# A change to a kernel

A Trainium2 kernel in Tile for eight cores. Each change is traced through the code before it is run; then its result is given, and at the end why.

## The inputs

From the reference program:

~~~python
D_MODEL = 1024
BATCH = 1
SEQ = 1024
DEPTH = 1
CONV_CH = D_MODEL // 2
CONV_K = 3
N_HEADS = 8
HEAD_DIM = (D_MODEL // 2) // N_HEADS
N_KV_HEADS = 2
GQA = N_HEADS // N_KV_HEADS
N_BRANCH = 3
CMP_BLOCK = 32
CMP_STRIDE = 16
CMP_HIDDEN = 256
SEL_BLOCK = 64
SEL_TOP = 16
WINDOW = 512
Q_BLOCK = 128
D_FF = ((8 * D_MODEL // 3 + 255) // 256) * 256
NORM_EPS = 1e-6
kernel_name = "hymba_conv_nsa_alibi_block"
_drawn_inputs = setup_float32
def setup_float32(seed: int = 0) -> dict:
    key = jax.random.key(0)
    ks = jax.random.split(key, 20)
    nrm = jax.random.normal
    d_in = sum(_proj_sizes())
    f = jnp.float32
    return {
        "x": nrm(ks[0], (BATCH, SEQ, D_MODEL), f),
        "norm1_g": 1.0 + 0.1 * nrm(ks[1], (DEPTH, D_MODEL), f),
        "w_in": nrm(ks[2], (DEPTH, D_MODEL, d_in), f) * D_MODEL ** -0.5,
        "conv_w": nrm(ks[3], (DEPTH, CONV_K, CONV_CH), f) * CONV_K ** -0.5,
        "k_cmp_pos": 0.1 * nrm(ks[4], (DEPTH, CMP_BLOCK, HEAD_DIM), f),
        "k_cmp_w1": nrm(ks[5], (DEPTH, CMP_BLOCK * HEAD_DIM, CMP_HIDDEN), f) * (CMP_BLOCK * HEAD_DIM) ** -0.5,
        "k_cmp_w2": nrm(ks[6], (DEPTH, CMP_HIDDEN, HEAD_DIM), f) * CMP_HIDDEN ** -0.5,
        "v_cmp_pos": 0.1 * nrm(ks[7], (DEPTH, CMP_BLOCK, HEAD_DIM), f),
        "v_cmp_w1": nrm(ks[8], (DEPTH, CMP_BLOCK * HEAD_DIM, CMP_HIDDEN), f) * (CMP_BLOCK * HEAD_DIM) ** -0.5,
        "v_cmp_w2": nrm(ks[9], (DEPTH, CMP_HIDDEN, HEAD_DIM), f) * CMP_HIDDEN ** -0.5,
        "gn_conv_g": 1.0 + 0.1 * nrm(ks[10], (DEPTH, CONV_CH), f),
        "gn_nsa_g": 1.0 + 0.1 * nrm(ks[11], (DEPTH, N_HEADS * HEAD_DIM), f),
        "w_out": nrm(ks[12], (DEPTH, CONV_CH + N_HEADS * HEAD_DIM, D_MODEL), f) * (CONV_CH + N_HEADS * HEAD_DIM) ** -0.5,
        "norm2_g": 1.0 + 0.1 * nrm(ks[13], (DEPTH, D_MODEL), f),
        "w_gate": nrm(ks[14], (DEPTH, D_MODEL, D_FF), f) * D_MODEL ** -0.5,
        "w_up": nrm(ks[15], (DEPTH, D_MODEL, D_FF), f) * D_MODEL ** -0.5,
        "w_down": nrm(ks[16], (DEPTH, D_FF, D_MODEL), f) * D_FF ** -0.5,
        "norm_f_g": 1.0 + 0.1 * nrm(ks[17], (D_MODEL,), f),
    }
def setup_float32(seed=0):
    import zlib
    import numpy as np
    out = dict(_drawn_inputs(seed))
    spreads = {}
    factors = {'k_cmp_pos': 8.0}
    for name, (base, spread) in spreads.items():
        noise = np.random.default_rng([zlib.crc32(name.encode()), seed]).standard_normal(out[name].shape)
        drawn = base * np.exp(spread * noise) if base else spread * noise
        out[name] = __import__('jax').numpy.asarray(drawn.astype(out[name].dtype))
    for name, factor in factors.items():
        out[name] = (out[name] * factor).astype(out[name].dtype)
    return out
def setup_inputs():
    return {k: jnp.asarray(v).astype(jnp.bfloat16) for k, v in setup_float32(0).items()}
~~~

## The kernel

This version passes the check below.

~~~python
import numpy as np
import ml_dtypes
import concourse.bass as bass
from concourse import mybir
from concourse.libnrt import PhysicalAddress
from concourse.masks import make_identity
from concourse.replica_groups import get_dma_mask_from_physical, logical_to_physical_core_id
AF = mybir.ActivationFunctionType
ALU = mybir.AluOpType
AX = mybir.AxisListType
BF = mybir.dt.bfloat16
F32 = mybir.dt.float32
GROUPS = [list(range(8))]
NEG = -1e30
GC = 0.7978845608028654
EPS = 1e-6
def input_shard_spec():
    return {
        "k_cmp_w1": (None, None, ("core_a", "core_b", "hbm")),
        "v_cmp_w1": (None, None, ("core_a", "core_b", "hbm")),
        "w_gate": (None, None, "hbm"),
        "w_up": (None, None, "hbm"),
        "w_down": (None, "hbm", None),
    }
def _to(arm, r):
    base = arm.logical - arm.logical % 8
    phys = logical_to_physical_core_id(base + r, arm.node_id_4)
    mask = get_dma_mask_from_physical(arm.pa.phys, phys)
    return dict(pid=PhysicalAddress.from_phys(phys).pnc, routing_id=arm.pa.rid, dma_engine_mask=mask)
def _landed(arm, senders):
    base = arm.logical - arm.logical % 8
    to = logical_to_physical_core_id(base + arm.logical % 8, arm.node_id_4)
    return sum(bin(get_dma_mask_from_physical(logical_to_physical_core_id(base + r, arm.node_id_4), to)).count("1")
               for r in senders)
def _tables():
    j = np.arange(1024)
    kc = np.stack([np.ones(1024), 32.0 * (j // 32), j % 32, np.ones(1024), np.ones(1024)])
    qc = np.zeros((8, 4, 1024))
    for h in range(8):
        s = 2.0 ** -(h + 1)
        qc[h] = np.stack([np.full(1024, s), np.full(1024, s), -s * 32.0 * (j // 32), -s * (j % 32)])
    ce = 16 * np.arange(63) + 31
    kcc = np.stack([np.ones(63), 32.0 * (ce // 32), ce % 32, np.ones(63), np.ones(63)])
    a = np.arange(128)
    mu = np.where(a[None, :] > a[:, None], NEG, 0.0)
    mw = np.where(a[None, :] <= a[:, None], NEG, 0.0)
    t = np.arange(1024)
    mc = np.where(ce[None, :] > t[:, None], NEG, 0.0)
    mcq = mc.reshape(8, 128, 63).transpose(1, 0, 2).reshape(128, 504)
    masks = np.concatenate([mu, mu.T, mw, mw.T, mcq], axis=1)
    hm = np.ones((8, 2))
    hm[0] = 0.0
    c = lambda v: np.ascontiguousarray(v).astype(ml_dtypes.bfloat16)
    return c(kc), c(qc), c(kcc), c(masks), c(mc.T), np.ascontiguousarray(hm).astype(np.float32)
def kernel(tc, ins, outs):
    nc = tc.nc
    out = outs[0]
    kc_np, qc_np, kcc_np, masks_np, mct_np, hm_np = _tables()
    t_kc = nc.inline_tensor(kc_np, name="t_kc")
    t_qc = nc.inline_tensor(qc_np, name="t_qc")
    t_kcc = nc.inline_tensor(kcc_np, name="t_kcc")
    t_masks = nc.inline_tensor(masks_np, name="t_masks")
    t_mct = nc.inline_tensor(mct_np, name="t_mct")
    t_hm = nc.inline_tensor(hm_np, name="t_hm")
    w_in = ins["w_in"][0].rearrange("(k p) c -> p k c", p=128)
    w_out = ins["w_out"][0].rearrange("(k p) c -> p k c", p=128)
    w_gate = ins["w_gate"][0].rearrange("(k p) c -> p k c", p=128)
    w_up = ins["w_up"][0].rearrange("(k p) c -> p k c", p=128)
    w_down = ins["w_down"][0].rearrange("(k p) c -> p k c", p=128)
    with tc.sbuf_pool(name="sb", bufs=1) as sb, tc.sbuf_pool(name="wk", bufs=2) as wk, \
            tc.psum_pool(name="pp", bufs=2) as pp:
        def ps_a(name, dt=F32, shape=None):
            return pp.tile(shape or [128, 512], dt, name=name, tag="pa", bufs=3)
        def ps_b(name, dt=F32, shape=None):
            return pp.tile(shape or [128, 512], dt, name=name, tag="pb", bufs=2)
        def ps_o(name, dt=F32, shape=None):
            return pp.tile(shape or [128, 512], dt, name=name, tag="po", bufs=1)
        def sml(name, dt=F32, shape=None):
            return pp.tile(shape or [128, 512], dt, name=name, tag="sml", bufs=1)
        def mid(name, dt=F32, shape=None):
            return pp.tile(shape or [128, 512], dt, name=name, tag="mid", bufs=1)
        def wslot(name, tag, shape=None):
            return sb.tile(shape or [128, 8, 512], BF, name=name, tag=tag)
        pid = nc.sync.partition_id()
        DC, DR = mybir.DependencyClass, mybir.DependencyReason
        def hold(ins_, on, cls=DC.Sync):
            tc.add_manual_dep(ins_.ins, on.ins.name, mybir.DependencyInfo(cls, DR.DATA), reason="load order")
        def ld(dst, src, on=None):
            d = nc.sync.dma_start(out=dst, in_=src)
            if on is not None:
                hold(d, on)
            return d
        E = mybir.EngineType
        order = tc.manual_schedule(engines={E.PE, E.Activation, E.DVE, E.SP})
        order.__enter__()
        warm = sb.tile([128, 512], BF, name="warm")
        nc.vector.memset(warm[:], 0.0)
        half_c = sb.tile([128, 1], F32, name="half_c")
        nc.vector.memset(half_c[:], -0.5)
        ones = sb.tile([128, 1], BF, name="ones")
        nc.vector.memset(ones[:], 1.0)
        x_sb = sb.tile([128, 1024], BF, name="x_sb", tag="t8")
        ld(x_sb[:], ins["x"][0, bass.ds(pid * 128, 128), :])
        wkv = sb.tile([128, 8, 792], BF, name="wkv", tag="B")
        wq = wslot("wq", "A")
        for half in range(2):
            ld(wkv[:, half * 4:half * 4 + 4], w_in[:, half * 4:half * 4 + 4, 2048:2840])
        vec2 = sb.tile([44, 128], BF, name="vec2")
        ld(vec2[0:12, :], ins["conv_w"].rearrange("o k (r f) -> (o k r) f", f=128))
        ld(vec2[12:28, :], ins["k_cmp_pos"].rearrange("o (r a) d -> (o r) (a d)", a=2))
        ld(vec2[28:44, :], ins["v_cmp_pos"].rearrange("o (r a) d -> (o r) (a d)", a=2))
        for half in range(2):
            ld(wq[:, half * 4:half * 4 + 4], w_in[:, half * 4:half * 4 + 4, 1536:2048])
        qas = {b: sb.tile([69, 1024], BF, name="qa" + b) for b in "swc"}
        kas = {b: sb.tile([69, 1024], BF, name="ka" + b) for b in "sw"}
        kac = sb.tile([69, 63], BF, name="kac")
        for b in "swc":
            ld(qas[b][65:69, :], t_qc[bass.ds(pid, 1)].rearrange("o r t -> (o r) t"))
        for b in "sw":
            ld(kas[b][64:69, :], t_kc[:, :])
        ld(kac[64:69, :], t_kcc[:, :])
        xh = sb.tile([2, 1024], BF, name="xh", tag="t2")
        hoff = nc.sync.snap((pid * 128 + 1022) % 1024)
        ld(xh[:], ins["x"][0, bass.ds(hoff, 2), :])
        hm = sb.tile([2, 1], F32, name="hm")
        ld(hm[:], t_hm[bass.ds(pid, 1), :].rearrange("o t -> t o"))
        vecs = sb.tile([24, 128], BF, name="vecs")
        nc.scalar.dma_start(out=vecs[0:8, :], in_=ins["norm1_g"].rearrange("o (r f) -> (o r) f", f=128))
        nc.scalar.dma_start(out=vecs[8:16, :], in_=ins["norm2_g"].rearrange("o (r f) -> (o r) f", f=128))
        nc.scalar.dma_start(out=vecs[16:20, :], in_=ins["gn_conv_g"].rearrange("o (r f) -> (o r) f", f=128))
        nc.scalar.dma_start(out=vecs[20:24, :], in_=ins["gn_nsa_g"].rearrange("o (r f) -> (o r) f", f=128))
        wact = sb.tile([128, 1], F32, name="wact")
        nc.scalar.activation(wact[:], warm[:, 0:1], AF.Exp)
        idt = sb.tile([128, 128], BF, name="idt")
        make_identity(nc, idt[:])
        vx = sb.tile([128, 8, 134], BF, name="vx", tag="t7")
        nc.gpsimd.memset(vx[:], 1.0)
        for b in "swc":
            nc.gpsimd.memset(qas[b][64:65, :], 0.0)
        vac = sb.tile([63, 65], BF, name="vac")
        nc.gpsimd.memset(vac[:, 64:65], 1.0)
        w1 = {kind: sb.tile([128, 16, 32], BF, name="w1" + kind) for kind in ("k", "v")}
        w2 = {kind: sb.tile([32, 8, 64], BF, name="w2" + kind) for kind in ("k", "v")}
        masks = sb.tile([128, 1016], BF, name="masks")
        mU, mUT, mW, mWT = (masks[:, i * 128:(i + 1) * 128] for i in range(4))
        mC = masks[:, 512:1016]
        mCT = sb.tile([63, 1024], BF, name="mCT")
        def rstd(ss, n, width, name):
            ms = sb.tile([n, 1], F32, name=name + "_ms")
            nc.gpsimd.tensor_scalar(ms[:], ss, 1.0 / width, EPS, op0=ALU.mult, op1=ALU.add)
            r = sb.tile([n, 1], F32, name=name + "_r")
            nc.gpsimd.tensor_tensor(r[:], ms[:], half_c[0:n], op=ALU.pow)
            return r
        wps = mid("wps")
        for _ in range(30):
            nc.tensor.matmul(wps[:, 0:256], warm[:, 0:128], warm[:, 0:256], start=True, stop=True)
        junk = sb.tile([128, 1024], BF, name="junk")
        ss1 = sb.tile([128, 1], F32, name="ss1")
        nc.scalar.activation(junk[:], x_sb[:], AF.Square, accum_out=ss1[:])
        r1 = rstd(ss1[:], 128, 1024, "n1")
        u = sb.tile([128, 1024], BF, name="u", tag="t3")
        nc.vector.tensor_scalar(u[:], x_sb[:], r1[:], None, op0=ALU.mult)
        pv = sml("pv", BF, [128, 24])
        nc.tensor.transpose(pv[:], vecs[:], idt[0:24, 0:24])
        vT = sb.tile([128, 24], F32, name="vT")
        nc.vector.tensor_copy(vT[:], pv[:])
        g1T, g2T, gcT, gnT = vT[:, 0:8], vT[:, 8:16], vT[:, 16:20], vT[:, 20:24]
        uT = sb.tile([128, 8, 130], BF, name="uT")
        ptrs = [ps_a("ptr", BF, [128, 4, 128]) for _ in range(2)]
        for k in range(8):
            nc.tensor.transpose(ptrs[k // 4][:, k % 4], u[:, k * 128:(k + 1) * 128], idt[:])
        nc.vector.tensor_tensor(uT[:, 0:4, 2:130], ptrs[0][:], g1T[:, 0:4].unsqueeze(2).to_broadcast([128, 4, 128]), op=ALU.mult)
        for k in range(4, 8):
            nc.scalar.activation(uT[:, k, 2:130], ptrs[1][:, k - 4], AF.Copy, scale=g1T[:, k:k + 1])
        xoff = [256, 512, 0, 128]
        cx = sb.tile([128, 4, 64], BF, name="cx")
        qx = sb.tile([64, 8, 128], BF, name="qx", tag="t6")
        kx = sb.tile([64, 8, 2, 128], BF, name="kx", tag="t4")
        rhs = lambda k: uT[:, k, 2:130]
        for a in (2, 3, 0, 1):
            pk = ps_a("pk", F32, [128, 128])
            for k in range(8):
                nc.tensor.matmul(pk[:], wkv[:, k, xoff[a]:xoff[a] + 128], rhs(k), start=k == 0, stop=k == 7)
            cp = nc.vector.tensor_copy if a in (2, 1) else nc.scalar.copy
            for h in range(2):
                hs = slice(h * 64, h * 64 + 64)
                if a < 2:
                    cp(kx[:, 4 * h:4 * h + 4, a], pk[hs].unsqueeze(1).to_broadcast([64, 4, 128]))
                else:
                    ev = pk[hs].rearrange("p (t e) -> p e t", e=2)
                    cp(cx[0:64, (a - 2) * 2 + h], ev[:, 0])
                    cxe = cp(cx[64:128, (a - 2) * 2 + h], ev[:, 1])
        for kind in ("k", "v"):
            ld(w1[kind][:], ins[kind + "_cmp_w1"][0].rearrange("(j p) c -> p j c", p=128), on=cxe)
        ck = sb.tile([128, 4, 8, 64], BF, name="ck", tag="t5")
        ckr = sb.tile([128, 8, 256], BF, name="ckr", tag="t9")
        with tc.collective(replica_groups=GROUPS, shared_outs=[ckr[:]], sems=1, stream="c") as cc:
            (s0,) = cc.sems
            cc.remote_dma_broadcast_einops(ckr[:], cx[:].rearrange("p a t -> p (a t)"), remote_sem=s0, repeat="R p f -> S p R f")
            cc.wait_inc(s0, 16, acquire=[ckr[:]])
        pvn = ps_b("pvn", F32, [128, 512])
        for k in range(8):
            nc.tensor.matmul(pvn[:, 0:128], rhs(k), wkv[:, k, 384:512], start=k == 0, stop=k == 7)
        for k in range(8):
            nc.tensor.matmul(pvn[:, 128:280], rhs(k), wkv[:, k, 640:792], start=k == 0, stop=k == 7)
        sg = sb.tile([128, 24], F32, name="sg")
        nc.scalar.activation(sg[:], pvn[:, 256:280], AF.Tanh, scale=0.5)
        for h in range(2):
            for b in range(2):
                nc.scalar.copy(vx[:, 4 * h:4 * h + 4, b * 65:b * 65 + 64],
                               pvn[:, b * 128 + h * 64:b * 128 + h * 64 + 64].unsqueeze(1).to_broadcast([128, 4, 64]))
        nc.vector.tensor_scalar(vx[:, :, 130:133], sg[:].rearrange("p (s b) -> p s b", b=3), 0.5, 0.5, op0=ALU.mult, op1=ALU.add)
        pqs = [ps_b("pq0", F32, [128, 2, 128]), mid("pq1", F32, [128, 2, 128])]
        for s in range(4):
            for k in range(8):
                nc.tensor.matmul(pqs[s // 2][:, s % 2], wq[:, k, s * 128:s * 128 + 128], rhs(k), start=k == 0, stop=k == 7)
        for e in range(2):
            nc.vector.tensor_scalar(qx[:, e:4:2], pqs[0][e * 64:e * 64 + 64], 0.125, None, op0=ALU.mult)
        for e in range(2):
            qxe = nc.scalar.activation(qx[:, 4 + e:8:2], pqs[1][e * 64:e * 64 + 64], AF.Copy, scale=0.125)
        ld(masks[:], t_masks[:, :], on=qxe)
        ld(mCT[:], t_mct[:, :])
        for kind in ("k", "v"):
            ld(w2[kind][:], ins[kind + "_cmp_w2"][0].rearrange("(r p) c -> p r c", p=32))
        vr = sb.tile([128, 8, 134], BF, name="vr")
        rt = lambda ap: ap.rearrange("p (r t) -> p r t", t=128)
        with tc.collective(replica_groups=GROUPS, shared_outs=[vr[:], qas["s"][:], kas["s"][:], kas["w"][:]], sems=4, stream="a") as cc:
            s0, s1, s2, s3 = cc.sems
            P2P = "R p S f -> S p R f"
            cc.remote_dma_broadcast_einops(rt(kas["s"][0:64, :]), kx[:, :, 0], remote_sem=s0, rearrange=P2P)
            cc.remote_dma_broadcast_einops(rt(kas["w"][0:64, :]), kx[:, :, 1], remote_sem=s1, rearrange=P2P)
            cc.remote_dma_broadcast_einops(vr[:], vx[:], remote_sem=s2, rearrange=P2P)
            cc.remote_dma_broadcast_einops(rt(qas["s"][0:64, :]), qx[:], remote_sem=s3, rearrange=P2P)
            cc.wait_inc(s0, 16, acquire=[kas["s"][:]])
            cc.wait_inc(s1, 16, acquire=[kas["w"][:]])
            cc.wait_inc(s2, 16, acquire=[vr[:]])
            xw = cc.wait_inc(s3, 16, acquire=[qas["s"][:]])
        pv2 = sml("pv2", BF, [128, 44])
        nc.tensor.transpose(pv2[:], vec2[:], idt[0:44, 0:44])
        cwT = sb.tile([128, 12], F32, name="cwT")
        nc.vector.tensor_copy(cwT[:], pv2[:, 0:12])
        posT = sb.tile([128, 32], BF, name="posT")
        nc.vector.tensor_copy(posT[:], pv2[:, 12:44])
        for a in range(4):
            nc.vector.tensor_copy(ck[:, a], ckr[:, :, a * 64:a * 64 + 64])
        ckf = ck[:].rearrange("p a r t -> p a (r t)")
        cb = sb.tile([32, 2], F32, name="cb")
        pb = ps_a("pb", F32, [32, 2])
        for ki, kind in enumerate(("k", "v")):
            for j in range(16):
                nc.tensor.matmul(pb[:, ki:ki + 1], w1[kind][:, j], posT[:, ki * 16 + j:ki * 16 + j + 1], start=j == 0, stop=j == 15)
        nc.vector.tensor_copy(cb[:], pb[:])
        ph = ps_a("ph", F32, [32, 4, 63])
        for ki, kind in enumerate(("k", "v")):
            for j in range(16):
                nc.tensor.matmul(ph[:, ki * 2:ki * 2 + 2], w1[kind][:, j], ckf[:, ki * 2:ki * 2 + 2, j:j + 497:8], start=j == 0, stop=j == 15)
        gt = [sb.tile([32, 4, 63], F32, name=f"gt{q}") for q in range(3)]
        hv, h2, h3 = gt
        for ki in range(2):
            nc.scalar.activation(hv[:, ki * 2:ki * 2 + 2], ph[:, ki * 2:ki * 2 + 2], AF.Identity, bias=cb[:, ki:ki + 1])
        nc.vector.tensor_tensor(h2[:], hv[:], hv[:], op=ALU.mult)
        nc.vector.tensor_scalar(h3[:], h2[:], 0.044715, 1.0, op0=ALU.mult, op1=ALU.add)
        nc.vector.tensor_tensor(h2[:], h3[:], hv[:], op=ALU.mult)
        nc.scalar.activation(h3[:], h2[:], AF.Tanh, scale=GC)
        hsb = sb.tile([32, 2, 2, 63], BF, name="hsb")
        nc.vector.scalar_tensor_tensor(hsb[:].rearrange("p k h n -> p (k h) n"), h3[:], 1.0, hv[:], op0=ALU.add, op1=ALU.mult)
        hx = sb.tile([32, 8, 2, 63], BF, name="hx")
        for h in range(2):
            nc.vector.tensor_copy(hx[:, 4 * h:4 * h + 4], hsb[:, :, h].unsqueeze(1).to_broadcast([32, 4, 2, 63]))
        hr = sb.tile([32, 8, 126], BF, name="hr")
        with tc.collective(replica_groups=GROUPS, shared_outs=[hr[:]], sems=1, stream="c") as cc:
            (s0,) = cc.sems
            cc.remote_dma_broadcast_einops(hr[:], hx[:].rearrange("p s k n -> p s (k n)"), remote_sem=s0, rearrange="R p S f -> S p R f")
            cc.wait_inc(s0, 16, acquire=[hr[:]])
        nc.gpsimd.tensor_copy(qas["w"][0:64, :], qas["s"][0:64, :])
        nc.gpsimd.tensor_copy(qas["c"][0:64, :], qas["s"][0:64, :])
        def halo():
            ssh = sb.tile([2, 1], F32, name="ssh")
            nc.scalar.activation(junk[0:2], xh[:], AF.Square, accum_out=ssh[:])
            rh = rstd(ssh[:], 2, 1024, "nh")
            rhm = sb.tile([2, 1], F32, name="rhm")
            nc.vector.tensor_tensor(rhm[:], rh[:], hm[:], op=ALU.mult)
            uh = sb.tile([2, 1024], BF, name="uh", tag="t1")
            nc.vector.tensor_scalar(uh[:], xh[:], rhm[:], None, op0=ALU.mult)
            pth = sml("pth", BF, [128, 8, 2])
            for k in range(8):
                nc.tensor.transpose(pth[:, k], uh[:, k * 128:(k + 1) * 128], idt[0:2, 0:2])
            nc.vector.tensor_tensor(uT[:, :, 0:2], pth[:], g1T.unsqueeze(2).to_broadcast([128, 8, 2]), op=ALU.mult)
        def cmp_kv():
            pkc = sml("pkc", F32, [64, 63])
            for r in range(8):
                nc.tensor.matmul(pkc[:], w2["k"][:, r], hr[:, r, 0:63], start=r == 0, stop=r == 7)
            last = nc.vector.tensor_scalar(kac[0:64, :], pkc[:], 0.5, None, op0=ALU.mult)
            pvc = mid("pvc", F32, [63, 64])
            for r in range(8):
                nc.tensor.matmul(pvc[:], hr[:, r, 63:126], w2["v"][:, r], start=r == 0, stop=r == 7)
            nc.vector.tensor_scalar(vac[:, 0:64], pvc[:], 0.5, None, op0=ALU.mult)
            return last
        o_x = sb.tile([128, 2, 8, 64], BF, name="o_x", tag="t6")
        o_acc = sb.tile([128, 8, 64], F32, name="o_acc", tag="t2")
        gcol = {"s": 131, "w": 132, "c": 130}
        vcol = {"s": 0, "w": 65}
        def add_group(i0, b, po, mode):
            isl = slice(i0, i0 + 4)
            pos = wk.tile([128, 4, 65], F32, name="pos", bufs=2)
            nc.scalar.copy(pos[:], po[:])
            rec = wk.tile([128, 4], F32, name="rec", bufs=4)
            if b == "c":
                nc.vector.tensor_scalar(rec[:], pos[:, :, 64], 1e-30, None, op0=ALU.max)
                nc.vector.reciprocal(rec[:], rec[:])
            else:
                nc.vector.reciprocal(rec[:], pos[:, :, 64])
            cf = wk.tile([128, 4], F32, name="cf", bufs=4)
            nc.vector.tensor_tensor(cf[:], rec[:], vr[:, isl, gcol[b]], op=ALU.mult)
            cfb = cf[:].unsqueeze(2).to_broadcast([128, 4, 64])
            if mode == "first":
                nc.gpsimd.tensor_tensor(o_acc[:, isl], pos[:, :, 0:64], cfb, op=ALU.mult)
            elif mode == "mid":
                tmp = wk.tile([128, 4, 64], F32, name="tmp", bufs=2)
                nc.gpsimd.tensor_tensor(tmp[:], pos[:, :, 0:64], cfb, op=ALU.mult)
                nc.gpsimd.tensor_tensor(o_acc[:, isl], tmp[:], o_acc[:, isl], op=ALU.add)
            else:
                tmp = wk.tile([128, 4, 64], F32, name="tmp", bufs=2)
                nc.vector.tensor_tensor(tmp[:], pos[:, :, 0:64], cfb, op=ALU.mult)
                for t in range(2):
                    two = lambda ap: ap.unsqueeze(2).to_broadcast([128, 2, 2, 64])
                    nc.vector.tensor_tensor(o_x[:, t, i0:i0 + 4].rearrange("p (a e) f -> p a e f", e=2),
                                            two(tmp[:, t::2]), two(o_acc[:, i0 + t:i0 + 4:2]), op=ALU.add)
        def keys(b, i):
            return list(range(0 if b == "s" else max(0, i - 4), i + 1))
        maxes = {}
        probs = {}
        def stage_a(b, i):
            qt = qas[b][:, i * 128:(i + 1) * 128]
            js = keys(b, i)
            n = len(js) * 128
            nch = (n + 511) // 512
            nm = wk.tile([128, 1], BF, name="nm", bufs=6)
            part = wk.tile([128, 2], F32, name="part", bufs=4) if nch > 1 else None
            for c in range(nch):
                c0, cw = c * 512, min(512, n - c * 512)
                k0 = js[0] * 128 + c0
                ps = ps_a("ps")
                extra = []
                if c == nch - 1:
                    extra.append((cw - 128, mU))
                if c == 0 and b == "w" and i >= 4:
                    extra.append((0, mW))
                for ei, (eo, em) in enumerate(extra):
                    nc.tensor.matmul(ps[:, eo:eo + 128], idt[:], em, start=ei == 0, stop=False, skip_group_check=True)
                nc.tensor.matmul(ps[:, 0:cw], qt, kas[b][:, k0:k0 + cw], start=not extra, stop=True, skip_group_check=True)
                if nch == 1:
                    nc.vector.tensor_reduce(nm[:], ps[:, 0:cw], axis=AX.X, op=ALU.max, negate=True)
                else:
                    nc.vector.tensor_reduce(part[:, c:c + 1], ps[:, 0:cw], axis=AX.X, op=ALU.max, negate=True)
            if nch > 1:
                nc.vector.tensor_tensor(nm[:], part[:, 0:1], part[:, 1:2], op=ALU.min)
            maxes[b, i] = nm
        def put_max(b, i):
            pr = sml("pr", F32, [65, 128])
            nc.tensor.matmul(pr[64:65, :], maxes[b, i][:], idt[:], start=True, stop=True)
            nc.scalar.copy(qas[b][64:65, i * 128:(i + 1) * 128], pr[64:65, :])
        def stage_b(b, i):
            qt = qas[b][:, i * 128:(i + 1) * 128]
            js = keys(b, i)
            pe = wk.tile([128, 1024], BF, name="pe", tag="b2", bufs=6)
            probs[b, i] = pe
            for c in range(0, len(js), 4):
                jc = js[c:c + 4]
                pt = ps_b("pt")
                for jj, j in enumerate(jc):
                    em = mUT if j == i else (mWT if (b == "w" and j == i - 4) else None)
                    dst = pt[:, jj * 128:(jj + 1) * 128]
                    nc.tensor.matmul(dst, kas[b][:, j * 128:(j + 1) * 128], qt, start=True, stop=em is None)
                    if em is not None:
                        nc.tensor.matmul(dst, idt[:], em, start=False, stop=True)
                nc.scalar.activation(pe[:, c * 128:(c + len(jc)) * 128], pt[:, 0:len(jc) * 128], AF.Exp)
        def stage_c(b, i, po):
            js = keys(b, i)
            pe = probs[b, i]
            for jj, j in enumerate(js):
                nc.tensor.matmul(po[:, i % 4], pe[:, jj * 128:(jj + 1) * 128], vr[:, j, vcol[b]:vcol[b] + 65],
                                 start=jj == 0, stop=jj == len(js) - 1)
        wc = {}
        for ci, nm_ in enumerate(("cc", "ch", "cb")):
            wc[nm_] = wslot("w" + nm_, "CDE"[ci])
            c0 = {"cb": 0, "cc": 512, "ch": 1024}[nm_]
            for hf in range(2):
                ld(wc[nm_][:, hf * 4:hf * 4 + 4], w_in[:, hf * 4:hf * 4 + 4, c0:c0 + 512], on=xw if ci + hf == 0 else None)
        yg = sb.tile([128, 4, 128], BF, name="yg")
        ysq = sb.tile([128, 4, 128], BF, name="ysq")
        conv_ps = {}
        def conv_mm(c, bi):
            if bi == 0:
                conv_ps[c] = mid("pc", F32, [128, 390])
            nm_ = ("cc", "ch", "cb")[bi]
            for k in range(8):
                nc.tensor.matmul(conv_ps[c][:, bi * 130:bi * 130 + 130], wc[nm_][:, k, c * 128:(c + 1) * 128], uT[:, k, :], start=k == 0, stop=k == 7)
        def conv_ew(c):
            pc = conv_ps[c]
            ccs = wk.tile([128, 260], F32, name="ccs", tag="b2", bufs=6)
            nc.vector.tensor_copy(ccs[:, 0:130], pc[:, 0:130])
            nc.vector.tensor_tensor(ccs[:, 130:260], ccs[:, 0:130], pc[:, 130:260], op=ALU.mult)
            uu = ccs[:, 130:260]
            t0 = wk.tile([128, 3, 128], F32, name="t0", tag="b2", bufs=6)
            nc.vector.tensor_scalar(t0[:, 0], uu[:, 0:128], cwT[:, c:c + 1], None, op0=ALU.mult)
            for q in (1, 2):
                nc.vector.scalar_tensor_tensor(t0[:, q], uu[:, q:q + 128], cwT[:, 4 * q + c:4 * q + c + 1], t0[:, q - 1], op0=ALU.mult, op1=ALU.add)
            y = ccs[:, 0:128]
            nc.vector.tensor_tensor(y, t0[:, 2], pc[:, 262:390], op=ALU.mult)
            nc.gpsimd.tensor_tensor(ysq[:, c], y, y, op=ALU.mult)
            nc.gpsimd.tensor_scalar(yg[:, c], y, gcT[:, c:c + 1], None, op0=ALU.mult)
        co = sb.tile([128, 1024], BF, name="co", tag="t1")
        rcs = []
        def conv_stat():
            pss = sml("pss", F32, [128, 1])
            for c in range(4):
                nc.tensor.matmul(pss[:], ysq[:, c], ones[:], start=c == 0, stop=c == 3)
            ssc = sb.tile([128, 1], F32, name="ssc")
            nc.vector.tensor_copy(ssc[:], pss[:])
            rcs.append(rstd(ssc[:], 128, 512, "nc"))
        def conv_out(d):
            pco = mid("pco")
            for c in range(4):
                nc.tensor.matmul(pco[:], yg[:, c], woc[:, c, d * 512:(d + 1) * 512], start=c == 0, stop=c == 3)
            nc.scalar.activation(co[:, d * 512:(d + 1) * 512], pco[:], AF.Copy, scale=rcs[0][:])
        nmc = sb.tile([128, 8], BF, name="nmc")
        pec = sb.tile([63, 1024], BF, name="pec", tag="t8")
        def cmp_a():
            psc = ps_a("psc", F32, [128, 504])
            nc.tensor.matmul(psc[:], idt[:], mC, start=True, stop=False, skip_group_check=True)
            for i in range(8):
                nc.tensor.matmul(psc[:, i * 63:(i + 1) * 63], qas["c"][:, i * 128:(i + 1) * 128], kac[:], start=False, stop=True, skip_group_check=True)
            mxc = sb.tile([128, 8], F32, name="mxc")
            nc.vector.tensor_reduce(mxc[:], psc[:].rearrange("p (i n) -> p i n", n=63), axis=AX.X, op=ALU.max)
            nc.vector.tensor_scalar(nmc[:], mxc[:], -1e29, -1.0, op0=ALU.max, op1=ALU.mult)
        def cmp_max(hf):
            pr = sml("prc", F32, [65, 512])
            for i in range(4):
                nc.tensor.matmul(pr[64:65, i * 128:(i + 1) * 128], nmc[:, hf * 4 + i:hf * 4 + i + 1], idt[:], start=True, stop=True)
            nc.scalar.copy(qas["c"][64:65, hf * 512:hf * 512 + 512], pr[64:65, :])
        def cmp_b(hf):
            sl = slice(hf * 512, hf * 512 + 512)
            ptc = ps_b("ptc", F32, [63, 512])
            nc.tensor.matmul(ptc[:], kac[:], qas["c"][:, sl], start=True, stop=False, skip_group_check=True)
            nc.tensor.matmul(ptc[:], idt[0:63, 0:63], mCT[:, sl], start=False, stop=True, skip_group_check=True)
            nc.scalar.activation(pec[:, sl], ptc[:], AF.Exp)
        def cmp_c(hf, mode):
            po = ps_o("poc", F32, [128, 4, 65])
            for i in range(4):
                nc.tensor.matmul(po[:, i], pec[:, (hf * 4 + i) * 128:(hf * 4 + i + 1) * 128], vac[:], start=True, stop=True)
            add_group(hf * 4, "c", po, mode)
        units = [("s", i) for i in (7, 6, 5, 4)] + [("w", i) for i in (7, 6, 5, 4)] + \
                [("s", i) for i in (3, 2, 1, 0)] + [("w", i) for i in (3, 2, 1, 0)]
        pos_ = {}
        def do_c(n):
            b, i = units[n]
            if n % 4 == 0:
                pos_[n // 4] = ps_o("po", F32, [128, 4, 65])
            stage_c(b, i, pos_[n // 4])
            if n % 4 == 3:
                add_group(i // 4 * 4, b, pos_[n // 4], ("first", "mid", "first", "last")[n // 4])
        LA = 3
        stage_a(*units[0])
        stage_a(*units[1])
        halo()
        stage_a(*units[2])
        put_max(*units[0])
        for n in range(16):
            if n + LA < 16:
                stage_a(*units[n + LA])
            if n + 1 < 16:
                put_max(*units[n + 1])
            if n >= 1:
                do_c(n - 1)
            if n == 3:
                ldev = cmp_kv()
                woc = wslot("woc", "F", [128, 4, 1024])
                ld(woc[:], w_out[:, 0:4], on=ldev)
                won = wslot("won", "G", [128, 4, 1024])
                ld(won[:], w_out[:, 4:8])
                x2 = sb.tile([128, 2, 1024], BF, name="x2")
                ld(x2[:], ins["x"][0, bass.ds((pid // 2) * 256, 256), :].rearrange("(s p) d -> p s d", p=128))
                wgt = sb.tile([128, 8, 1408], BF, name="wgt")
                wut = sb.tile([128, 8, 1408], BF, name="wut")
                wds = [sb.tile([128, 4, 1024], BF, name="wd0", tag="A"), sb.tile([128, 4, 1024], BF, name="wd1", tag="B")]
                gf = sb.tile([128, 1024], BF, name="gf", tag="t3")
                for wt, wsrc in ((wgt, w_gate), (wut, w_up)):
                    ld(wt[:, :, 0:512], wsrc[:, :, 0:512])
            if n == 8:
                cmp_a()
            if n in (9, 10):
                cmp_max(n - 9)
            if 4 <= n < 16:
                conv_mm((n - 4) // 3, (n - 4) % 3)
                if (n - 4) % 3 == 2:
                    conv_ew((n - 4) // 3)
            stage_b(*units[n])
            if n in (10, 11):
                cmp_b(n - 10)
            if n == 12:
                cmp_c(1, "last")
                cmp_c(0, "mid")
        do_c(15)
        conv_stat()
        conv_out(0)
        conv_out(1)
        o_r = sb.tile([128, 2, 8, 64], BF, name="o_r", tag="t7")
        co2 = sb.tile([128, 2, 1024], BF, name="co2", tag="t4")
        with tc.collective(replica_groups=GROUPS, shared_outs=[o_r[:], co2[:]], sems=3, stream="o") as cc:
            s0, s1, s2 = cc.sems
            for t, st in ((0, s0), (1, s2)):
                cc.remote_dma_broadcast_einops(o_r[:, t], o_x[:, t], remote_sem=st, rearrange="R p S f -> S p R f")
            for arm in tc.SwitchCoreId([E.Pool], n=256):
                r = arm.logical % 8
                for q in (r ^ 1, r):
                    cc.remote_dma(co2[:, r % 2], co[:], remote_sem=s1, **_to(arm, q))
            cc.wait_inc(s0, 16, acquire=[o_r[:, 0]])
            cc.wait_inc(s2, 16, acquire=[o_r[:, 1]])
            cc.wait_inc(s1, 32, acquire=[co2[:]])
        hb = sb.tile([128, 2, 1024], F32, name="hb", tag="E")
        for t in range(2):
            nc.gpsimd.tensor_tensor(hb[:, t], co2[:, t], x2[:, t], op=ALU.add)
        ov = o_r[:].rearrange("p s r f -> p s (r f)")
        h = sb.tile([128, 2, 1024], F32, name="h", tag="F")
        u2T = sb.tile([128, 8, 256], BF, name="u2T", tag="t5")
        outp = {}
        def out_proj(t):
            ssn = sb.tile([128, 1], F32, name=f"ssn{t}")
            sq = nc.scalar.activation(junk[:, 0:512], ov[:, t], AF.Square, accum_out=ssn[:])
            pot = ps_a("pot", BF, [128, 4, 128])
            for c in range(4):
                nc.tensor.transpose(pot[:, c], ov[:, t, c * 128:(c + 1) * 128], idt[:])
            oT = wk.tile([128, 4, 128], BF, name="oT")
            nc.vector.tensor_tensor(oT[:], pot[:], gnT.unsqueeze(2).to_broadcast([128, 4, 128]), op=ALU.mult)
            rn = rstd(ssn[:], 128, 512, f"nn{t}")
            ss2 = sb.tile([128, 2], F32, name=f"ss2{t}")
            for d in range(2):
                ds_ = slice(d * 512, (d + 1) * 512)
                pno = ps_b("pno")
                for c in range(4):
                    nc.tensor.matmul(pno[:], oT[:, c], won[:, c, ds_], start=c == 0, stop=c == 3)
                nc.vector.scalar_tensor_tensor(h[:, t, ds_], pno[:], rn[:], hb[:, t, ds_], op0=ALU.mult, op1=ALU.add)
                nc.scalar.activation(junk[:, ds_], h[:, t, ds_], AF.Square, accum_out=ss2[:, d:d + 1])
            ss2s = sb.tile([128, 1], F32, name=f"ss2s{t}")
            nc.vector.tensor_tensor(ss2s[:], ss2[:, 0:1], ss2[:, 1:2], op=ALU.add)
            r2 = rstd(ss2s[:], 128, 1024, f"n2{t}")
            u2 = wk.tile([128, 1024], BF, name="u2", tag="b2", bufs=6)
            nc.vector.tensor_scalar(u2[:], h[:, t], r2[:], None, op0=ALU.mult)
            outp[t] = u2
            return sq
        def u2_turn(t):
            u2 = outp[t]
            for hf in range(2):
                pu2 = ps_a("pu2", BF, [128, 4, 128])
                for k in range(4):
                    nc.tensor.transpose(pu2[:, k], u2[:, (hf * 4 + k) * 128:(hf * 4 + k + 1) * 128], idt[:])
                ks = slice(hf * 4, hf * 4 + 4)
                if hf:
                    nc.vector.tensor_tensor(u2T[:, ks, t * 128:(t + 1) * 128], pu2[:], g2T[:, ks].unsqueeze(2).to_broadcast([128, 4, 128]), op=ALU.mult)
                else:
                    for k in range(4):
                        nc.scalar.activation(u2T[:, k, t * 128:(t + 1) * 128], pu2[:, k], AF.Copy, scale=g2T[:, k:k + 1])
        act = sb.tile([128, 11, 256], BF, name="act")
        CH = ((0, 4), (4, 4), (8, 3))
        def gate_up(t, q):
            f0, nf = CH[q]
            tk = slice(t * 128, t * 128 + 128)
            cw = nf * 128
            pg = ps_a("pg")
            pu = ps_b("pu")
            for dst, wt in ((pg, wgt), (pu, wut)):
                for f in range(nf):
                    for k in range(8):
                        nc.tensor.matmul(dst[:, f * 128:(f + 1) * 128], wt[:, k, (f0 + f) * 128:(f0 + f + 1) * 128], u2T[:, k, tk], start=k == 0, stop=k == 7)
            th = wk.tile([128, 512], F32, name="th", tag="b2", bufs=6)
            nc.scalar.activation(th[:, 0:cw], pg[:, 0:cw], AF.Tanh, scale=0.5)
            sl_ = wk.tile([128, 512], F32, name="sl_", tag="b2", bufs=6)
            nc.vector.scalar_tensor_tensor(sl_[:, 0:cw], th[:, 0:cw], 1.0, pg[:, 0:cw], op0=ALU.add, op1=ALU.mult)
            nc.vector.tensor_tensor(act[:, f0:f0 + nf, tk], sl_[:, 0:cw].rearrange("p (a b) -> p a b", b=128),
                                    pu[:, 0:cw].rearrange("p (a b) -> p a b", b=128), op=ALU.mult)
        gots = sb.tile([128, 2, 1024], BF, name="gots", tag="t9")
        def down(t):
            mine = wk.tile([128, 1024], F32, name="mine", tag="f4", bufs=2)
            part = wk.tile([128, 1024], BF, name="part_dn", tag="b2", bufs=6)
            tk = slice(t * 128, t * 128 + 128)
            pds = [sml("pd"), mid("pd2")]
            with tc.collective(replica_groups=GROUPS, shared_outs=[gots[:, t]], sems=2, stream=f"d{t}") as cc:
                for d in range(2):
                    ds_ = slice(d * 512, (d + 1) * 512)
                    for f in range(11):
                        nc.tensor.matmul(pds[d][:], act[:, f, tk], wds[f // 4][:, f % 4, ds_], start=f == 0, stop=f == 10)
                    nc.scalar.activation(part[:, ds_], pds[d][:], AF.Copy, scale=0.5)
                    nc.vector.scalar_tensor_tensor(mine[:, ds_], pds[d][:], 0.5, h[:, t, ds_], op0=ALU.mult, op1=ALU.add)
                    for arm in tc.SwitchCoreId([E.Pool], n=256):
                        cc.remote_dma(gots[:, t, ds_], part[:, ds_], remote_sem=cc.sems[d], **_to(arm, arm.logical % 8 ^ 1))
                for d in range(2):
                    cc.wait_inc(cc.sems[d], 16, acquire=[gots[:, t, d * 512:(d + 1) * 512]])
            return mine
        allos = [sb.tile([128, 4, 1024], BF, name=f"allo{t}", tag="CD"[t]) for t in range(2)]
        def finish(t, mine):
            hf_ = wk.tile([128, 1024], F32, name="hf_", tag="f4", bufs=2)
            ss3 = sb.tile([128, 2], F32, name=f"ss3{t}")
            for d in range(2):
                ds_ = slice(d * 512, (d + 1) * 512)
                nc.vector.tensor_tensor(hf_[:, ds_], mine[:, ds_], gots[:, t, ds_], op=ALU.add)
                nc.scalar.activation(junk[:, ds_], hf_[:, ds_], AF.Square, accum_out=ss3[:, d:d + 1])
            ss3s = sb.tile([128, 1], F32, name=f"ss3s{t}")
            nc.vector.tensor_tensor(ss3s[:], ss3[:, 0:1], ss3[:, 1:2], op=ALU.add)
            r3 = rstd(ss3s[:], 128, 1024, f"n3{t}")
            fin = wk.tile([128, 1024], BF, name="fin", tag="b2", bufs=6)
            nc.vector.scalar_tensor_tensor(fin[:], hf_[:], r3[:], gf[:], op0=ALU.mult, op1=ALU.mult)
            allo = allos[t]
            with tc.collective(replica_groups=GROUPS, shared_outs=[allo[:]], sems=1, stream=f"g{t}") as cc:
                (s0,) = cc.sems
                for arm in tc.SwitchCoreId([E.Pool], n=256):
                    r = arm.logical % 8
                    if r % 2 == t:
                        cc.remote_dma(allo[:, r // 2], fin[:], remote_sem=s0, **_to(arm, 0))
                    else:
                        cc.wait_entry_barrier(synchronizes=[allo[:]])
                    if r == 0:
                        cc.wait_inc(s0, _landed(arm, range(t, 8, 2)), acquire=[allo[:]])
            nc.sync.dma_start(out=out[0].rearrange("(r s p) f -> s p r f", p=128, s=2)[t], in_=allo[:])
        for t in range(2):
            nc.gpsimd.memset(allos[t][:], 0.0)
        got_o = out_proj(0)
        out_proj(1)
        for c0, cw in ((512, 512), (1024, 384)):
            for wt, wsrc in ((wgt, w_gate), (wut, w_up)):
                ld(wt[:, :, c0:c0 + cw], wsrc[:, :, c0:c0 + cw], on=got_o if c0 == 512 else None)
        wds.append(sb.tile([128, 4, 1024], BF, name="wd2", tag="G"))
        for q in range(3):
            ld(wds[q][:, 0:min(4, 11 - 4 * q)], w_down[:, 4 * q:min(11, 4 * q + 4)])
        ld(gf[:], ins["norm_f_g"][:].partition_broadcast(128))
        u2_turn(0)
        gate_up(0, 0)
        u2_turn(1)
        gate_up(0, 1)
        gate_up(0, 2)
        mg = down(0)
        gate_up(1, 0)
        gate_up(1, 1)
        finish(0, mg)
        gate_up(1, 2)
        mg = down(1)
        finish(1, mg)
        order.__exit__(None, None, None)
~~~

## The check

Each version is built for the chip and then run in the instruction-level simulator with its race detector on. The run must end, and the outputs must be finite and agree with the reference within bounds. A version can fail by a data race, a semaphore race, a deadlock, NaN or inf, wrong values, a read of memory that it has not written, or a refusal by the build. The simulator fills memory that was never written with NaN and refuses most reads of bytes that still belong to an earlier tile. Tile gives a tile its slot at its first write; tiles of one tag take their slots in the order in which the code first writes them, while other ready work may be reordered; a deadlock over slots is found when the kernel is built. The race detector takes semaphore waits and drains, with what follows from them, as order. Queue order serves between TensorE's matmuls and transposes, except in the row-tile case below; on another engine it does not order a compute instruction's write after an earlier compute instruction's read, whatever the distance. It also counts as data races, when nothing orders them, two engines on one PSUM bank and 32-partition quadrant, reads included; two matmuls from different row tiles of one tiling mode into one bank and quadrant; and two Pool instructions in which different Q7 cores both read or both write the same 16 partitions, the cores being counted from each operand's start partition. A wait on an engine's compute instruction covers its earlier compute instructions. Most reads of SBUF or PSUM bytes last written under another tensor's name are refused, padding included.

## Change 1, to the kernel above

~~~diff
--- before.py
+++ after.py
@@ -109,11 +109,16 @@
         ld(vec2[0:12, :], ins["conv_w"].rearrange("o k (r f) -> (o k r) f", f=128))
         ld(vec2[12:28, :], ins["k_cmp_pos"].rearrange("o (r a) d -> (o r) (a d)", a=2))
         ld(vec2[28:44, :], ins["v_cmp_pos"].rearrange("o (r a) d -> (o r) (a d)", a=2))
+        w1 = {kind: sb.tile([128, 16, 32], BF, name="w1" + kind) for kind in ("k", "v")}
+        for kind in ("k", "v"):
+            ld(w1[kind][:], ins[kind + "_cmp_w1"][0].rearrange("(j p) c -> p j c", p=128))
         for half in range(2):
             ld(wq[:, half * 4:half * 4 + 4], w_in[:, half * 4:half * 4 + 4, 1536:2048])
-        qas = {b: sb.tile([69, 1024], BF, name="qa" + b) for b in "swc"}
-        kas = {b: sb.tile([69, 1024], BF, name="ka" + b) for b in "sw"}
-        kac = sb.tile([69, 63], BF, name="kac")
+        qas = {b: sb.tile([128, 1024], BF, name="qa" + b) for b in "swc"}
+        kas = {b: sb.tile([128, 1024], BF, name="ka" + b) for b in "sw"}
+        kac = sb.tile([128, 63], BF, name="kac")
+        for one in (*kas.values(), *qas.values(), kac):
+            nc.vector.memset(one[64:128, :], 0.0)
         for b in "swc":
             ld(qas[b][65:69, :], t_qc[bass.ds(pid, 1)].rearrange("o r t -> (o r) t"))
         for b in "sw":
@@ -135,11 +140,8 @@
         make_identity(nc, idt[:])
         vx = sb.tile([128, 8, 134], BF, name="vx", tag="t7")
         nc.gpsimd.memset(vx[:], 1.0)
-        for b in "swc":
-            nc.gpsimd.memset(qas[b][64:65, :], 0.0)
         vac = sb.tile([63, 65], BF, name="vac")
         nc.gpsimd.memset(vac[:, 64:65], 1.0)
-        w1 = {kind: sb.tile([128, 16, 32], BF, name="w1" + kind) for kind in ("k", "v")}
         w2 = {kind: sb.tile([32, 8, 64], BF, name="w2" + kind) for kind in ("k", "v")}
         masks = sb.tile([128, 1016], BF, name="masks")
         mU, mUT, mW, mWT = (masks[:, i * 128:(i + 1) * 128] for i in range(4))
@@ -190,8 +192,7 @@
                     ev = pk[hs].rearrange("p (t e) -> p e t", e=2)
                     cp(cx[0:64, (a - 2) * 2 + h], ev[:, 0])
                     cxe = cp(cx[64:128, (a - 2) * 2 + h], ev[:, 1])
-        for kind in ("k", "v"):
-            ld(w1[kind][:], ins[kind + "_cmp_w1"][0].rearrange("(j p) c -> p j c", p=128), on=cxe)
+        ld(masks[:, 0:512], t_masks[:, 0:512], on=cxe)
         ck = sb.tile([128, 4, 8, 64], BF, name="ck", tag="t5")
         ckr = sb.tile([128, 8, 256], BF, name="ckr", tag="t9")
         with tc.collective(replica_groups=GROUPS, shared_outs=[ckr[:]], sems=1, stream="c") as cc:
@@ -218,10 +219,6 @@
             nc.vector.tensor_scalar(qx[:, e:4:2], pqs[0][e * 64:e * 64 + 64], 0.125, None, op0=ALU.mult)
         for e in range(2):
             qxe = nc.scalar.activation(qx[:, 4 + e:8:2], pqs[1][e * 64:e * 64 + 64], AF.Copy, scale=0.125)
-        ld(masks[:], t_masks[:, :], on=qxe)
-        ld(mCT[:], t_mct[:, :])
-        for kind in ("k", "v"):
-            ld(w2[kind][:], ins[kind + "_cmp_w2"][0].rearrange("(r p) c -> p r c", p=32))
         vr = sb.tile([128, 8, 134], BF, name="vr")
         rt = lambda ap: ap.rearrange("p (r t) -> p r t", t=128)
         with tc.collective(replica_groups=GROUPS, shared_outs=[vr[:], qas["s"][:], kas["s"][:], kas["w"][:]], sems=4, stream="a") as cc:
@@ -258,22 +255,23 @@
         hv, h2, h3 = gt
         for ki in range(2):
             nc.scalar.activation(hv[:, ki * 2:ki * 2 + 2], ph[:, ki * 2:ki * 2 + 2], AF.Identity, bias=cb[:, ki:ki + 1])
-        nc.vector.tensor_tensor(h2[:], hv[:], hv[:], op=ALU.mult)
-        nc.vector.tensor_scalar(h3[:], h2[:], 0.044715, 1.0, op0=ALU.mult, op1=ALU.add)
-        nc.vector.tensor_tensor(h2[:], h3[:], hv[:], op=ALU.mult)
-        nc.scalar.activation(h3[:], h2[:], AF.Tanh, scale=GC)
-        hsb = sb.tile([32, 2, 2, 63], BF, name="hsb")
-        nc.vector.scalar_tensor_tensor(hsb[:].rearrange("p k h n -> p (k h) n"), h3[:], 1.0, hv[:], op0=ALU.add, op1=ALU.mult)
-        hx = sb.tile([32, 8, 2, 63], BF, name="hx")
-        for h in range(2):
-            nc.vector.tensor_copy(hx[:, 4 * h:4 * h + 4], hsb[:, :, h].unsqueeze(1).to_broadcast([32, 4, 2, 63]))
-        hr = sb.tile([32, 8, 126], BF, name="hr")
-        with tc.collective(replica_groups=GROUPS, shared_outs=[hr[:]], sems=1, stream="c") as cc:
-            (s0,) = cc.sems
-            cc.remote_dma_broadcast_einops(hr[:], hx[:].rearrange("p s k n -> p s (k n)"), remote_sem=s0, rearrange="R p S f -> S p R f")
-            cc.wait_inc(s0, 16, acquire=[hr[:]])
         nc.gpsimd.tensor_copy(qas["w"][0:64, :], qas["s"][0:64, :])
         nc.gpsimd.tensor_copy(qas["c"][0:64, :], qas["s"][0:64, :])
+        hsb = sb.tile([32, 2, 2, 63], BF, name="hsb")
+        hx = sb.tile([32, 8, 2, 63], BF, name="hx")
+        hr = sb.tile([32, 8, 126], BF, name="hr")
+        def gelu():
+            nc.vector.tensor_tensor(h2[:], hv[:], hv[:], op=ALU.mult)
+            nc.vector.tensor_scalar(h3[:], h2[:], 0.044715, 1.0, op0=ALU.mult, op1=ALU.add)
+            nc.vector.tensor_tensor(h2[:], h3[:], hv[:], op=ALU.mult)
+            nc.scalar.activation(h3[:], h2[:], AF.Tanh, scale=GC)
+            nc.vector.scalar_tensor_tensor(hsb[:].rearrange("p k h n -> p (k h) n"), h3[:], 1.0, hv[:], op0=ALU.add, op1=ALU.mult)
+            for h in range(2):
+                nc.vector.tensor_copy(hx[:, 4 * h:4 * h + 4], hsb[:, :, h].unsqueeze(1).to_broadcast([32, 4, 2, 63]))
+            with tc.collective(replica_groups=GROUPS, shared_outs=[hr[:]], sems=1, stream="c") as cc:
+                (s0,) = cc.sems
+                cc.remote_dma_broadcast_einops(hr[:], hx[:].rearrange("p s k n -> p s (k n)"), remote_sem=s0, rearrange="R p S f -> S p R f")
+                cc.wait_inc(s0, 16, acquire=[hr[:]])
         def halo():
             ssh = sb.tile([2, 1], F32, name="ssh")
             nc.scalar.activation(junk[0:2], xh[:], AF.Square, accum_out=ssh[:])
@@ -291,7 +289,7 @@
             for r in range(8):
                 nc.tensor.matmul(pkc[:], w2["k"][:, r], hr[:, r, 0:63], start=r == 0, stop=r == 7)
             last = nc.vector.tensor_scalar(kac[0:64, :], pkc[:], 0.5, None, op0=ALU.mult)
-            pvc = mid("pvc", F32, [63, 64])
+            pvc = sml("pvc", F32, [63, 64])
             for r in range(8):
                 nc.tensor.matmul(pvc[:], hr[:, r, 63:126], w2["v"][:, r], start=r == 0, stop=r == 7)
             nc.vector.tensor_scalar(vac[:, 0:64], pvc[:], 0.5, None, op0=ALU.mult)
@@ -382,11 +380,15 @@
                 nc.tensor.matmul(po[:, i % 4], pe[:, jj * 128:(jj + 1) * 128], vr[:, j, vcol[b]:vcol[b] + 65],
                                  start=jj == 0, stop=jj == len(js) - 1)
         wc = {}
+        ld(masks[:, 512:1016], t_masks[:, 512:1016], on=xw)
+        ld(mCT[:], t_mct[:, :])
+        for kind in ("k", "v"):
+            ld(w2[kind][:], ins[kind + "_cmp_w2"][0].rearrange("(r p) c -> p r c", p=32))
         for ci, nm_ in enumerate(("cc", "ch", "cb")):
             wc[nm_] = wslot("w" + nm_, "CDE"[ci])
             c0 = {"cb": 0, "cc": 512, "ch": 1024}[nm_]
             for hf in range(2):
-                ld(wc[nm_][:, hf * 4:hf * 4 + 4], w_in[:, hf * 4:hf * 4 + 4, c0:c0 + 512], on=xw if ci + hf == 0 else None)
+                ld(wc[nm_][:, hf * 4:hf * 4 + 4], w_in[:, hf * 4:hf * 4 + 4, c0:c0 + 512])
         yg = sb.tile([128, 4, 128], BF, name="yg")
         ysq = sb.tile([128, 4, 128], BF, name="ysq")
         conv_ps = {}
@@ -462,10 +464,10 @@
                 add_group(i // 4 * 4, b, pos_[n // 4], ("first", "mid", "first", "last")[n // 4])
         LA = 3
         stage_a(*units[0])
+        gelu()
         stage_a(*units[1])
-        halo()
+        put_max(*units[0])
         stage_a(*units[2])
-        put_max(*units[0])
         for n in range(16):
             if n + LA < 16:
                 stage_a(*units[n + LA])
@@ -491,36 +493,40 @@
                 cmp_a()
             if n in (9, 10):
                 cmp_max(n - 9)
-            if 4 <= n < 16:
-                conv_mm((n - 4) // 3, (n - 4) % 3)
-                if (n - 4) % 3 == 2:
-                    conv_ew((n - 4) // 3)
+            if n == 1:
+                halo()
+            if 2 <= n < 14:
+                conv_mm((n - 2) // 3, (n - 2) % 3)
+                if (n - 2) % 3 == 2:
+                    conv_ew((n - 2) // 3)
             stage_b(*units[n])
+            if n == 14:
+                conv_stat()
+            if n == 15:
+                conv_out(0)
+                conv_out(1)
             if n in (10, 11):
                 cmp_b(n - 10)
             if n == 12:
                 cmp_c(1, "last")
                 cmp_c(0, "mid")
         do_c(15)
-        conv_stat()
-        conv_out(0)
-        conv_out(1)
         o_r = sb.tile([128, 2, 8, 64], BF, name="o_r", tag="t7")
         co2 = sb.tile([128, 2, 1024], BF, name="co2", tag="t4")
         with tc.collective(replica_groups=GROUPS, shared_outs=[o_r[:], co2[:]], sems=3, stream="o") as cc:
             s0, s1, s2 = cc.sems
-            for t, st in ((0, s0), (1, s2)):
-                cc.remote_dma_broadcast_einops(o_r[:, t], o_x[:, t], remote_sem=st, rearrange="R p S f -> S p R f")
             for arm in tc.SwitchCoreId([E.Pool], n=256):
                 r = arm.logical % 8
                 for q in (r ^ 1, r):
                     cc.remote_dma(co2[:, r % 2], co[:], remote_sem=s1, **_to(arm, q))
+            for t, st in ((0, s0), (1, s2)):
+                cc.remote_dma_broadcast_einops(o_r[:, t], o_x[:, t], remote_sem=st, rearrange="R p S f -> S p R f")
+            cc.wait_inc(s1, 32, acquire=[co2[:]])
             cc.wait_inc(s0, 16, acquire=[o_r[:, 0]])
             cc.wait_inc(s2, 16, acquire=[o_r[:, 1]])
-            cc.wait_inc(s1, 32, acquire=[co2[:]])
         hb = sb.tile([128, 2, 1024], F32, name="hb", tag="E")
-        for t in range(2):
-            nc.gpsimd.tensor_tensor(hb[:, t], co2[:, t], x2[:, t], op=ALU.add)
+        nc.vector.tensor_tensor(hb[:, 0], co2[:, 0], x2[:, 0], op=ALU.add)
+        nc.gpsimd.tensor_tensor(hb[:, 1], co2[:, 1], x2[:, 1], op=ALU.add)
         ov = o_r[:].rearrange("p s r f -> p s (r f)")
         h = sb.tile([128, 2, 1024], F32, name="h", tag="F")
         u2T = sb.tile([128, 8, 256], BF, name="u2T", tag="t5")
@@ -622,8 +628,6 @@
                     if r == 0:
                         cc.wait_inc(s0, _landed(arm, range(t, 8, 2)), acquire=[allo[:]])
             nc.sync.dma_start(out=out[0].rearrange("(r s p) f -> s p r f", p=128, s=2)[t], in_=allo[:])
-        for t in range(2):
-            nc.gpsimd.memset(allos[t][:], 0.0)
         got_o = out_proj(0)
         out_proj(1)
         for c0, cw in ((512, 512), (1024, 384)):
@@ -637,6 +641,8 @@
         gate_up(0, 0)
         u2_turn(1)
         gate_up(0, 1)
+        for t in range(2):
+            nc.vector.memset(allos[t][:], 0.0)
         gate_up(0, 2)
         mg = down(0)
         gate_up(1, 0)
~~~

### Trace

1. Hunks in order.
 - `w1` tiles and loads move up with no hold.
 - `qas`, `kas`, `kac` grow to 128 partitions; DVE zeroes rows 64:128; the Pool memsets of `qas` row 64 go.
 - `masks` loads in two parts (on `cxe`, on `xw`); `mCT` and `w2` loads move after the exchange.
 - The GELU and second "c" collective become `gelu()`, called after `stage_a(*units[0])`.
 - `pvc` goes from tag `mid` to `sml`.
 - `put_max(*units[0])` moves up; `halo()` moves to n == 1; conv runs at n = 2..13, `conv_stat` at 14, `conv_out` at 15.
 - The "o" collective sends and waits for `co2` first; `hb` splits over DVE and Pool.
 - The `allos` memsets move to DVE, between `gate_up(0, 1)` and `gate_up(0, 2)`.

2. Contraction rows. `nc.tensor.matmul(ps[:, 0:cw], qt, kas[b][:, k0:k0 + cw]...)` now contracts 128 rows. Does any row hold unwritten NaN? For `qas["s"]`: rows 0:64 come from the exchange, 64 from the memset, 65:69 from `t_qc`, 69:128 from the memset. `qas["w"]` and `qas["c"]` receive 0:64 from the two `nc.gpsimd.tensor_copy` lines. `kas`: 0:64 remote, 64:69 `t_kc`, 69:128 zero. `kac`: 0:64 from `cmp_kv` at n = 3, 64:69 `t_kcc`, the rest zero. The loop `(*kas.values(), *qas.values(), kac)` names all six. Rows 69:128 add 0·0, so scores are unchanged.

3. Row 64. It must be 0 when `stage_a` reads it, then hold the negated maximum. The memset covers it and the `t_qc` load begins at 65, so the zero survives. `put_max(*units[0])` follows `stage_a(*units[0])`; in the loop `put_max(*units[n + 1])` follows that unit's `stage_a` by at least two units. `cmp_a` at 8 reads zeros and `cmp_max` writes at 9 and 10. The memset writes 64 partitions from 64, 2-byte SBUF, legal for VectorE. The memset and the loads over it are tracked write-after-write accesses, and no memset waits on SP.

4. Footprint: a `[69, 1024]` tile already reserved its bytes on every partition, so the wider tiles add nothing. `w1` only moves.

5. Do readers of the split loads find their bytes? `mU`, `mUT`, `mW`, `mWT` lie in columns 0:512, loaded on `cxe` before the first `stage_a`. `mC` is 512:1016, loaded after `xw`, read at n = 8. `mCT` is read at 10; `w2` at 3. SP order is masks half, `mCT`, `w2`, six `wc` loads, then `woc` held on `ldev`. `ldev` needs `w2`, which SP issues earlier, so SP never waits on itself. The removed hold on the first `wc` load is replaced by the masks hold ahead of it; its data dependences do not need it.

6. `gelu()`. `hv` is written before, outside it; `h2`, `h3`, `hsb`, `hx`, `hr` exist before the call. Can slot order cycle? `pb`, `ph` and two `ps` tiles share three `pa` slots. `pb` is freed by the `cb` copy and `ph` by the two Identity activations, both earlier in DVE and ACT order. `stage_a` of unit 0 needs only collective "a", whose sends precede it on every core. DVE then does reductions, `h2`, `h3`, `h2`; ACT does the Tanh; DVE does `hsb`, `hx`. Nothing on that path needs `hr`. The first reader of `hr` is `cmp_kv`, at n = 3, after the send.

7. `halo()` at n == 1. Its `rstd` runs on Pool, perhaps behind the `hr` wait; the peers' sends do not depend on this core's halo, so DVE waits a finite time. `uT[:, :, 0:2]` is written at n = 1 and first read by `conv_mm(0, 0)` at n = 2. Tag `t2`: `xh` is read at n = 1, while `o_acc` is first written through `do_c(3)` at n = 4. Tag `t1`: `uh` is first written at n = 1 and `co` at n = 15. Both orders hold.

8. PSUM `mid`: `pc` for c = 0 opens at 2 and ends in `conv_ew(0)` at 4; then 5..7, 8..10, 11..13, and the two `pco` tiles at 15. A `pvc` in `mid` at n = 3 would have fallen inside the open `pc`; in `sml` it does not. `sml` at n = 3: `pr` of unit 4 is copied by ACT, `pkc` is read by DVE into `kac`, then `pvc`. At n = 1: `pr` of unit 2, then `pth`. At 14: `pr` of unit 15, then `pss`. At each step the evacuation precedes the next allocation in code order.

9. Tag `b2` with six slots: first writes run pe0, pe1, pe2, pe3, ccs, t0 (n = 4), pe4. pe4 needs pe0's slot, freed by `do_c(0)` at n = 1. The next conv set at n = 7 follows pe4, pe5, pe6 and takes slots of pe3 (freed by `do_c(3)` at 4) and older. The `ccs` slot also needs Pool's `ysq` and `yg`, neither of which waits on a later probability tile. At n = 13 the last set and at 14 the `pss` matmul follow likewise.

10. `conv_stat` at 14 reads the four `ysq` columns, the last made at 13. `conv_out` at 15 needs `woc` (loaded from n = 3) and `rcs[0]`, appended at 14. Pool's `rstd` needs only the DVE copy `ssc`. ACT then copies `pos` for `do_c(15)`, which nothing in conv awaits.

11. "o" collective. `s1` gets two sends of 16, from the pair, and the wait is 32; `s0` and `s2` still wait 16. No semaphore changes meaning. The first remote send now stands inside the `SwitchCoreId` arms; does every core pass the entry barrier? Every arm sends twice, so none skips it, and `down` also opens its collective with sends in arms. How the builder carries the barrier from the arms to the later broadcasts is not printed. The printed lines show no core or buffer left out, since `shared_outs` lists both `o_r` and `co2`.

12. `hb[:, 0]` on DVE and `hb[:, 1]` on Pool write disjoint bytes; both read after the `co2` acquire, and both operands start at partition 0, so the different-quadrant hang of the Trainium skill's VectorE page does not arise. Tag `E` held `wcb`, last read at n = 13. `h` takes `F` from `woc` after `conv_out(1)`.

13. `allos` on DVE: tags C and D held `wcc` and `wch`, read last at 11 and 12. The memsets precede `finish(0, mg)`, whose collective declares `allo` shared, so the ready signal depends on a tracked DVE write. Only core 0 receives data; other cores store the zeros, written before the output DMA. DVE merely spends time here.

14. Weighing. Row coverage, slot orders and load dependences close on printed lines. The riskiest new access is the 128-row read of `kas`, `qas`, `kac`, closed by `nc.vector.memset(one[64:128, :], 0.0)`. What remains is a slight doubt over the barrier opened in the switch arms ahead of a broadcast. The forecast is a pass.

Verdict before the run: it passes the check (chance of passing: 83 in 100).

### Result

The version passed the check.

## Why change 1 passed

A near version deadlocked:

~~~text
concourse.bass_interp.DeadlockException: Deadlock detected!
Tile pvc_671 (needed by I-672, InstMatmult from kernel.py::294) is waiting for a slot of tag 'mid' of pool 'pp' (bufs=1); all of that tag's slots are held by pc_620.
If the tiles on a line above must be live at the same time, raise bufs= for their tag or give some of them another tag.
Core 0, ins I-673, InstMatmult from kernel.py::294 deadlocked waiting for instruction I-672, InstMatmult from kernel.py::294 to start in instruction I-673
Core 0, ins I-674, InstMatmult from kernel.py::294 deadlocked waiting for instruction I-673, InstMatmult from kernel.py::294 to start in instruction I-674
[cut]
~~~

From that version to this one:

~~~diff
--- before.py
+++ after.py
@@ -290,5 +290,5 @@
                 nc.tensor.matmul(pkc[:], w2["k"][:, r], hr[:, r, 0:63], start=r == 0, stop=r == 7)
             last = nc.vector.tensor_scalar(kac[0:64, :], pkc[:], 0.5, None, op0=ALU.mult)
-            pvc = mid("pvc", F32, [63, 64])
+            pvc = sml("pvc", F32, [63, 64])
             for r in range(8):
                 nc.tensor.matmul(pvc[:], hr[:, r, 63:126], w2["v"][:, r], start=r == 0, stop=r == 7)
~~~

The tightest place is the single-slot PSUM tag `mid` at n = 3. The change starts the convolution at n = 2: `conv_mm(0, 0)` allocates `pc` from `mid`, and `pc` stays open until `conv_ew(0)` reads it at n = 4. Between them, at n = 3, `cmp_kv()` runs.

In the near version `pvc` also came from `mid`. The message names exactly this: `pvc_671` waits for a slot of tag 'mid' (bufs=1), held by `pc_620`. PE's order is fixed by `manual_schedule`, so the `pvc` matmuls stand ahead of `conv_mm(0, 1)` and `conv_mm(0, 2)`. Without those `conv_ew(0)` cannot finish with `pc`, so the slot is never released.

Here `pvc = sml("pvc", F32, [63, 64])` takes the other tag. In `sml` the tiles before it are `pr`, emptied by `nc.scalar.copy`, and `pkc`, emptied by the `kac` `tensor_scalar`. Neither evacuation needs later PE work, so `pvc` gets its slot.

In the kernel before the change `pvc` could use `mid` because conv began at n = 4, after `cmp_kv()`. The deciding rule, from the message and the code: a tile of a one-buffer tag cannot be written while another tile's uses of that slot remain behind it on the same fixed queue.

On a chip. No chip run of this version is shown, and a pass in the simulator leaves that open.

The trace in hindsight. The forecast was right. Step 8 decided it: `pc` open from 2 to 4, `pvc` at 3, now in `sml`; the near run confirms that reading.

Step 7 is false in "perhaps behind the `hr` wait": `cc.wait_inc` by default executes nothing and holds no engine; later accesses of `hr` wait, and `rstd` touches none. Its conclusion stands without it.

Step 6's "needs only collective "a"" is too narrow: on PE's fixed order the `ph` matmuls stand ahead of `stage_a(*units[0])`, and they read `ck`, filled from `ckr` of the first "c" exchange. That exchange's sends also come earlier, so the conclusion holds.

Step 9's "takes slots of pe3 (freed by `do_c(3)` at 4) and older" is a guess: the printed code does not show which free slot is picked.

Step 11 left open the entry barrier of sends in switch arms ahead of a broadcast; the pass settles it for the simulator. Other counts hold on recount.

To carry over. When work that keeps a one-buffer PSUM tile open over several loop trips is moved earlier, list every other tile of that tag first written in those trips; if one stands between the open tile's first and last matmul on a fixed PE order, the build deadlocks.
